# A change to a kernel

A Trainium2 kernel in Tile. Each change is traced through the code before it is run; then its result is given, and at the end why.

## The inputs

From the reference program:

~~~python
D_MODEL = 1024
BATCH = 1
SEQ = 256
DEPTH = 2
N_A = DEPTH // 2
N_B = DEPTH - N_A
CONV_WIDTH = 31
N_HEADS = 8
HEAD_DIM = 64
V_DIM = 2 * HEAD_DIM
QK_WIDTH = 2 * N_HEADS * HEAD_DIM
V_WIDTH = N_HEADS * V_DIM
N_BUCKETS = 32
MAX_DISTANCE = 128
Q_BLOCK = 128
N_EXPERTS = 16
N_GROUPS = 4
EXPERTS_PER_GROUP = N_EXPERTS // N_GROUPS
TOP_K = 2
D_EXPERT = 512
ALPHA = (2.0 * DEPTH) ** 0.25
BETA = (8.0 * DEPTH) ** -0.25
LN_EPS = 1e-5
DEPTH_2 = 1
N_META = 16
SSD_HEAD_DIM = 64
SSD_INNER = D_MODEL
SSD_HEADS = SSD_INNER // SSD_HEAD_DIM
SSD_GROUPS = 2
SSD_STATE = 128
SSD_CONV = 4
CHUNK = 128
SB_HEAD_DIM = 64
SB_WIDTH = D_MODEL
SB_HEADS = SB_WIDTH // SB_HEAD_DIM
MIX_WIDTH = SSD_INNER + SB_WIDTH
D_FF = 256 * ((8 * D_MODEL // 3 + 255) // 256)
FFN_CONV = 3
EPS = 1e-6
XBC_WIDTH = SSD_INNER + 2 * SSD_GROUPS * SSD_STATE
OFF_Z = 0
OFF_XBC = OFF_Z + SSD_INNER
OFF_DT = OFF_XBC + XBC_WIDTH
OFF_Q = OFF_DT + SSD_HEADS
OFF_K = OFF_Q + SB_WIDTH
OFF_V = OFF_K + SB_WIDTH
def setup_inputs(seed=0):
    out = dict(first_inputs(seed))
    for name, value in second_inputs(seed + 1).items():
        if name != "x":
            out[name + "_2"] = value
    return out
def setup_inputs(seed=0):
    import zlib
    import numpy as np
    out = dict(_drawn_inputs(seed))
    spreads = {}
    factors = {'b_subln_g': 2.852, 'ssd_conv_b_2': 6.832, 'ffn_conv_b_2': 8.0}
    for name, (base, spread) in spreads.items():
        noise = np.random.default_rng([zlib.crc32(name.encode()), seed]).standard_normal(out[name].shape)
        drawn = base * np.exp(spread * noise) if base else spread * noise
        out[name] = __import__('jax').numpy.asarray(drawn.astype(out[name].dtype))
    for name, factor in factors.items():
        out[name] = (out[name] * factor).astype(out[name].dtype)
    return out
~~~

## The kernel

This version passes the check below. Parts that the changes do not touch are left out, as marked.

~~~python
import math
from contextlib import ExitStack
import ml_dtypes
import numpy as np
import concourse.bass as bass
import concourse.tile as tile
from concourse import mybir
F32 = mybir.dt.float32
FR = mybir.dt.float32r
BF16 = mybir.dt.bfloat16
I32 = mybir.dt.int32
AF = mybir.ActivationFunctionType
ALU = mybir.AluOpType
AX = mybir.AxisListType
P = 128
D = 1024
KT = D // P
T = 256
TB = T // P
# ... lines 20 to 24 left out
NE = 16
# ... lines 26 to 46 left out
TAPS = 4
# ... lines 48 to 55 left out
COLS = {
    "a": [("b_pw1", 16), ("w_dw", KT * CW), ("b_dw", KT), ("a_g", KT), ("a_b", KT)],
    "m": [("subln_g", 1), ("mix_g0", KT), ("mix_b0", KT), ("ffn_g0", KT), ("ffn_b0", KT), ("mix_g1", KT), ("mix_b1", KT),
          ("router_w", KT * NE), ("groups", NE)],
# ... lines 60 to 62 left out
COL_AT = {}
# ... lines 64 to 68 left out
ROWS = [("b_pw2", D), ("mix_g0", D), ("mix_b0", D), ("ffn_g0", D), ("ffn_b0", D), ("mix_g1", D), ("mix_b1", D),
        ("ffn_post", D), ("router_b", NE), ("dt_bias", 16), ("a_log", 16), ("lam", 256)]
ROW_AT = {}
# ... lines 72 to 76 left out
def shape_constants():
# ... lines 78 to 81 left out
    return {
        "m": {"ident": np.eye(P), "iota": np.broadcast_to(1 + np.arange(CAP), (P, CAP)), "tie": np.broadcast_to(tie.reshape(1, 16), (P, 16))},
# ... lines 84 to 104 left out
CST, CST_AT = {}, {}
# ... lines 106 to 114 left out
def pack(I):
# ... lines 116 to 144 left out
    c["router_w"] = g["router_w"].reshape(KT, P, NE).transpose(1, 0, 2).reshape(P, -1)
    c["groups"] = (np.arange(P)[:, None] % 32 == np.arange(NE)[None, :]).astype(np.float32)
# ... lines 147 to 174 left out
    for l in range(DEPTH):
        us = []
        for p in range(NE // 2):
# ... lines 178 to 198 left out
class Net:
    LAG = LAGS[0]
    def __init__(self, tc, I, out, dbg=None):
        self.tc = tc
        self.nc = tc.nc
        self.I = I
# ... lines 205 to 208 left out
        self.live = []
# ... lines 210 to 214 left out
        self.held = {}
# ... lines 216 to 221 left out
        self.held[name] = pool.tile(list(src.shape), BF16 if name[-1] == "b" else F32, name=name)
        dma(self.held[name], src)
    def col(self, name, j=0, n=1):
        g, at = COL_AT[name]
        return self.held[f"cols_{g}"][:, at + j:at + j + n]
    def cst(self, name):
        g, at, n = CST_AT[name]
        return self.held[f"cst_{g}"][:, at:at + n]
    def row(self, name, pool, tag, late=False):
        at, n = ROW_AT[name]
        t = pool.tile([P, n], F32, tag=tag, name=f"row_{name}")
        src = self.I["rows"]
        (self.load if late else self.nc.scalar.dma_start)(t, bass.AP(tensor=src.tensor, offset=src.offset + at, ap=[[0, P], [1, n]]))
# ... lines 235 to 237 left out
    def bank(self, name):
        return self.ps.tile([P, 512], F32, tag="ps", name=name)
    def pool(self, ctx, name, bufs, side="right", **k):
        return ctx.enter_context(self.tc.tile_pool(name=name, bufs=bufs, side=side, reuse_waits="tile", **k))
    def order(self, phases):
        plan = []
        add = lambda nm, *ix: plan.extend((nm, i, s) for i in ix for s in range(2))
# ... lines 245 to 267 left out
        t = self.rings[ring].tile([P, 1024], F32, tag="unit", name=f"u_{nm}_{i}_{s}")
# ... lines 269 to 294 left out
    def after(self, ins, prev):
        self.tc.add_manual_dep(ins.ins, prev.ins.name, mybir.DependencyInfo(mybir.DependencyClass.NoSync, mybir.DependencyReason.DATA), reason="order")
        return ins
    def expect(self, label, prev, engines=(mybir.EngineType.PE,)):
        self.tc.mark_branch_hint_location(label, "LikelyTaken", engines)
        ends = [b.instructions[-1] for b in self.tc._region_blocks() if len(b.instructions)]
        hint, = [i for i in ends if isinstance(i, mybir.BassTileBranchHintPlaceholder)]
        self.tc.add_manual_dep(hint, prev.ins.name, mybir.DependencyInfo(mybir.DependencyClass.NoSync, mybir.DependencyReason.DATA), reason="order")
# ... lines 303 to 306 left out
    def warm(self, n):
        pw = self.bank("warm")
        for _ in range(n):
            m = self.nc.tensor.matmul(pw, self.warm_b, self.warm_b[:, 0:1].to_broadcast([P, 512]), start=True, stop=True)
            self.tc.keep_in_program_order(m)
    def split_half(self, w, s, lo=None, pin=None):
        nc = self.nc
        w = w[s]
        h = self.wsp.tile([P, 1024], FR, tag="wh", name="wh")
        l = self.wsp.tile([P, 1024], FR, tag="wl", name="wl")
# ... lines 317 to 321 left out
        if lo == "both":
            for eng, c in ((nc.vector, slice(0, 512)), (nc.gpsimd, slice(512, 1024))):
                eng.tensor_tensor(l[:, c], w[:, c], h[:, c].bitcast(F32), ALU.subtract)
        else:
            eng.tensor_tensor(l, w, h.bitcast(F32), ALU.subtract)
# ... lines 327 to 367 left out
    def normalize(self, src, dst, name, table=None):
        nc = self.nc
        mv = self.tiny.tile([P, TB, 2], F32, tag="bnmv", name=f"mv_{name}")
        for tb in range(TB):
# ... lines 372 to 382 left out
        for tb in range(TB):
            c = slice(tb, tb + 1)
            nc.vector.tensor_scalar(dst[tb][:, :512], src[tb][0], mv[:, tb, 0:1], r[:, c], op0=ALU.subtract, op1=ALU.mult)
# ... lines 386 to 388 left out
    def to_fm(self, src, evac, name):
        nc = self.nc
        for i in range(KT // 2):
            bank = self.bank(f"fm_{name}{i}").rearrange("p (j t) -> p j t", j=2)
            for tb in range(TB):
                for j in range(2):
                    nc.tensor.transpose(bank[:, j, tb * P:(tb + 1) * P], src[tb][:, (2 * i + j) * P:(2 * i + j + 1) * P], self.ident)
# ... lines 396 to 458 left out
    def inject(self, name):
        xs = [self.act.tile([P, D], F32, tag=f"xacc{tb}", name=f"inj_{name}{tb}") for tb in range(TB)]
        for tb in range(TB):
# ... lines 462 to 466 left out
    def first_loads(self, between=lambda: None):
# ... lines 468 to 476 left out
        self.ident = self.cst("ident")
        self.rbias = self.row("router_b", self.const, "router_b")
    def rel_bias(self, pool):
# ... lines 480 to 489 left out
        nc.scalar.dma_start(self.vecd, vec.unsqueeze(1).to_broadcast([NH, P, 384]))
# ... lines 491 to 498 left out
    def phase_a(self, late, early, c3):
# ... lines 500 to 503 left out
        xh = a.tile([P, KT, T], FR, tag="ah", name="xh")
        xl = a.tile([P, KT, T], FR, tag="al", name="xl")
# ... lines 506 to 511 left out
        for q in range(4):
            s = slice(2 * q, 2 * q + 2)
# ... lines 514 to 517 left out
            nc.vector.tensor_tensor(xl[:, s], xT[:, s], xh[:, s].bitcast(F32), ALU.subtract)
# ... lines 519 to 524 left out
        AT = [0] + [CONV_SHARED + i * CW for i in range(NPE - 1)]
        hph = e1.tile([P, NPE, PADW + T], FR, name="hph")
        hpl = e1.tile([P, NPE, PADW + T], FR, name="hpl")
        NW = AT[-1] + CW
        wch = e1.tile([P, NW], FR, name="wch")
        wcl = e1.tile([P, NW], F32, name="wcl")
        for at, j, n in ((0, CONV_PE[0], CONV_SHARED), (CONV_SHARED, CONV_PE[1], NW - CONV_SHARED)):
            taps = self.col("w_dw", j * CW, n)
            nc.gpsimd.tensor_copy(wch[:, at:at + n], taps)
            nc.gpsimd.tensor_tensor(wcl[:, at:at + n], taps, wch[:, at:at + n].bitcast(F32), ALU.subtract)
        def diags():
            n = 0
            for i in range(NPE):
                for k in range(0, taps_of(i), TAPS):
                    t = e4.tile([P, 2, TAPS, P], FR, tag="dg", name=f"dg{i}_{k}")
                    at, m = AT[i] + k, min(TAPS, taps_of(i) - k)
                    for s, w in enumerate((wch.bitcast(F32), wcl)):
                        if n < DIAGS or n % 2:
                            for q in range(m):
                                d = nc.scalar.activation(t[:, s, q], self.ident, AF.Copy, scale=w[:, at + q:at + q + 1])
                                if n == 0 and s == 0 and q == 0:
                                    self.tc.keep_in_program_order(d)
                        else:
                            nc.gpsimd.tensor_tensor(t[:, s, :m], self.ident.unsqueeze(1).to_broadcast([P, m, P]),
                                                    w[:, at:at + m].unsqueeze(2).to_broadcast([P, m, P]), ALU.mult)
                    n += 1
                    yield t
        def split_h(j):
            i = CONV_PE.index(j)
            nc.scalar.activation(hph[:, i], hp[:, j], AF.Copy)
            nc.gpsimd.tensor_tensor(hpl[:, i], hp[:, j], hph[:, i].bitcast(F32), ALU.subtract)
# ... lines 556 to 565 left out
        res = [self.act.tile([P, D], F32, tag=f"xacc{tb}", name=f"res{tb}") for tb in range(TB)]
        n = [self.act.tile([P, D], F32, tag=f"x{tb}", name=f"n{tb}") for tb in range(TB)]
        for j in range(KT):
# ... lines 569 to 580 left out
            sg = e2.tile([P, T], F32, tag="sg", name=f"sg{j}")
            nc.scalar.activation(sg, pb[:, 0], AF.Sigmoid, bias=self.col("b_pw1", KT + j))
            nc.vector.scalar_tensor_tensor(hp[:, j, PADW:], pb[:, 1], self.col("b_pw1", j), sg, op0=ALU.add, op1=ALU.mult)
# ... lines 584 to 587 left out
        for tb in range(TB):
            self.load(res[tb], self.I["x"][tb * P:(tb + 1) * P])
        for i, j in enumerate(CONV_PE):
            pc = self.bank(f"cv{j}")[:, :T]
            n_taps = taps_of(i)
            for c in range(0, n_taps, TAPS):
                t = dg.pop(0) if dg else next(dgs)
                for k in range(c, min(c + TAPS, n_taps)):
                    s = slice(k, k + T)
# ... lines 597 to 604 left out
        for tb in range(TB):
            halves.append([self.bank(f"ty{tb}{h}") for h in range(2)])
            for j in range(KT):
                nc.tensor.transpose(halves[tb][j // 4][:, j % 4 * P:(j % 4 + 1) * P], y[:, j, tb * P:(tb + 1) * P], self.ident)
# ... lines 609 to 613 left out
        sh = a.tile([P, KT, T], FR, tag="ah", name="sh")
        sl = a.tile([P, KT, T], FR, tag="al", name="sl")
        def evac(j, pt):
            s = a2.tile([P, T], F32, tag="sil", name=f"sil{j}")
            nc.scalar.activation(s, pt, AF.Silu, bias=self.col("a_b", j), scale=self.col("a_g", j))
            nc.vector.tensor_copy(sh[:, j], s)
            nc.vector.tensor_tensor(sl[:, j], s, sh[:, j].bitcast(F32), ALU.subtract)
        self.to_fm(n, evac, "s")
        for tb in range(TB):
# ... lines 623 to 630 left out
        self.open_ring(c3, "ring4", RING4)
        return res
    def proj_q(self, nm, units, ah, al, done, pp=None, lo=None):
        pp = pp or [[self.bank(f"{nm}_{tb}{nh}") for nh in range(2)] for tb in range(TB)]
        k0 = 0
        for u in units:
            w = self.unit(nm, u)
            hl = {}
            steps = [(kk, tb, nh) for kk in range(2) for tb in range(TB) for nh in range(2)]
            if u == KT // 2 - 1:
                steps.sort(key=lambda x: x[1:])
            for kk, tb, nh in steps:
                if kk not in hl:
                    hl[kk] = self.split_half(w, kk, lo=lo if not k0 else None)
                    k0 += 1
                wh, wl = hl[kk]
                k = 2 * u + kk
                s = slice(nh * 512, nh * 512 + 512)
                t = slice(tb * P, tb * P + P)
                self.mm3(pp[tb][nh], ah[:, k, t], al[:, k, t], wh[:, s], wl[:, s], k == 0, k == KT - 1)
                if k == KT - 1:
                    done(tb, nh, pp[tb][nh])
        return pp
    def mix_rows(self, l, late=True):
        return [self.row(f"mix_{c}{l}", self.yy, t, late) for c, t in (("g", "yh"), ("b", "yl"))]
    def moe(self, l, n, gname, bname, last_rings, rows):
        nc = self.nc
        with ExitStack() as ctx:
            b1 = self.pool(ctx, f"mb1_{l}", 1)
            b2 = self.pool(ctx, f"mb2_{l}", 2)
            self.LAG = LAGS[1]
            self.retire = {r: f"moe{l}" for r in last_rings}
            xacc = n
            xnh, xnl = [], []
            for tb in range(TB):
                xnh.append(self.act.tile([P, D], FR, tag=f"x{tb}", name=f"nh_{l}{tb}"))
                xnl.append(b1.tile([P, D], FR, tag=f"nl{tb}", name=f"nl_{l}{tb}"))
                nc.scalar.activation(xnh[tb], n[tb], AF.Copy)
            g_row, b_row = rows
            x1T = b1.tile([P, KT, T], F32, tag="xe", name=f"x1T{l}")
            def evac(j, pt):
                d = x1T[:, j]
                if j // 2 % 2 == 0:
                    nc.vector.tensor_scalar(d, pt, self.col(gname, j), self.col(bname, j), op0=ALU.mult, op1=ALU.add)
                else:
                    nc.scalar.activation(d, pt, AF.Identity, bias=self.col(bname, j), scale=self.col(gname, j))
            self.to_fm(n, evac, f"x1T{l}")
            lg = self.bank(f"lg{l}")
            for k in range(KT):
                r = slice(32 * (k % 4), 32 * (k % 4) + 32)
                nc.tensor.matmul(lg[r, :T], self.col("router_w", NE * k, 32), x1T[:, k], start=k < 4, stop=k >= 4)
            lgs = b1.tile([P, T], F32, tag="h", name=f"lgs{l}")
            nc.scalar.activation(lgs, lg[:, :T], AF.Copy)
            pa = self.bank(f"aff{l}")
            for tb in range(TB):
                nc.tensor.matmul(pa[:, tb * NE:(tb + 1) * NE], lgs[:, tb * P:(tb + 1) * P], self.col("groups", 0, NE), start=True, stop=True)
            aff = b1.tile([P, TB, NE], F32, name=f"affs{l}")
            nc.scalar.activation(aff, pa[:, :TB * NE].rearrange("p (t e) -> p t e", t=TB), AF.Sigmoid)
# ... lines 689 to 695 stand in the diff
                for tb in range(TB):
# ... lines 697 to 705 stand in the diff
                        c = slice(j * P, (j + 1) * P)
                        for tb in range(TB):
                            sel = st[:, tb].rearrange("p e s -> p (e s)")
                            i0 = nc.tensor.matmul(px[:, k], xnh[tb][:, c], sel, start=tb == 0, stop=False)
                            if g:
                                self.after(i0, self.upped)
                            nc.tensor.matmul(px[:, k], xnl[tb][:, c], sel, start=False, stop=tb == TB - 1)
                        if k:
                            nc.scalar.activation(xe[:, j], px[:, k], AF.Identity, bias=self.col(bname, j), scale=self.col(gname, j))
                        else:
# ... lines 716 to 732 stand in the diff
                self.upped = nc.tensor.matmul(ps[64:128], b, rb, start=first, stop=last)
            def two_halves(i, s, k):
                return [self.half(f"moe{l}", i + e, s).rearrange("p (k n) -> p k n", k=k) for e in range(2)]
            def up(p, q, xe, name):
                ps = self.bank(f"{name}{l}{p}")
                for h in range(2):
                    for s in range(2):
                        wa, wb = two_halves(12 * p + 4 * q + 2 * h, s, 2)
                        for kk in range(2):
                            k = 4 * h + 2 * s + kk
                            o = P * (p % 2)
                            col2(ps, xe[:, k, o:o + 64], xe[:, k, o + 64:o + 128], wa[:, kk], wb[:, kk], k == 0, k == KT - 1)
                return ps
            def combine(yh, yl, sT, p, last=None, tbs=range(TB)):
                pin = (lambda ins: self.after(ins, self.upped)) if last and p < 7 or tbs == [0] else lambda ins: None
                for tb in tbs:
                    for nh in range(2):
                        pc = last[tb][nh] if last else self.bank(f"pc{l}{p}{tb}{nh}")
                        s = slice(nh * 512, nh * 512 + 512)
                        pin(nc.tensor.matmul(pc, sT[:, tb], yh[:, s], start=not last, stop=False))
                        pin(nc.tensor.matmul(pc, sT[:, tb], yl[:, s], start=False, stop=not last or p == 7))
# ... lines 754 to 761 stand in the diff
                self.after(nc.vector.scalar_tensor_tensor(xacc[tb], n[tb], ALPHA, g_row, op0=ALU.mult, op1=ALU.mult), self.taken)
                nc.vector.scalar_tensor_tensor(xacc[tb], b_row, ALPHA, xacc[tb], op0=ALU.mult, op1=ALU.add)
            prev = sums = None
            def split(tb, high, low, eng):
                xh, xl = [self.act.tile([P, D], FR, tag=t, name=f"x{c}_{l}{tb}") for c, t in (("h", high), ("l", low))]
                nc.scalar.activation(xh, xacc[tb], AF.Copy)
                eng.tensor_tensor(xl, xacc[tb], xh.bitcast(F32), ALU.subtract)
                return xh, xl
            def residual(tb, xh, xl):
                for nh in range(2):
                    s = slice(nh * 512, (nh + 1) * 512)
                    nc.tensor.matmul(sums[tb][nh], identr, xh[:, s], start=True, stop=False)
                    nc.tensor.matmul(sums[tb][nh], identr, xl[:, s], start=False, stop=False)
            for p in range(8):
                if p == 7:
                    parts = split(0, "x0", "x1", nc.gpsimd)
                pg = up(p, 0, xe, "pg")
                if p == 7:
                    sums = [[self.bank(f"sum{l}{tb}{nh}") for nh in range(2)] for tb in range(TB)]
                    residual(0, *parts)
# ... lines 782 to 810 stand in the diff
                if p > 1:
                    combine(*prev, sums, range(TB) if p % 2 and p < 7 else [1])
                sT, gc = sg.pop(p)
                py = [self.bank(f"py{l}{p}{nh}") for nh in range(2)]
                for hh in range(2):
                    for kk in range(2):
                        wa, wb = two_halves(12 * p + 8 + 2 * hh, kk, 1)
                        k = 2 * hh + kk
                        for nh in range(2):
                            s = slice(nh * 512, nh * 512 + 512)
                            col2(py[nh], hT[:, k, 0:64], hT[:, k, 64:128], wa[:, 0, s], wb[:, 0, s], k == 0, k == 3)
                yh = self.yy.tile([P, D], FR, tag="yh", name=f"yh{l}{p}")
                yl = self.yy.tile([P, D], FR, tag="yl", name=f"yl{l}{p}")
                for nh in range(2):
                    s = slice(nh * 512, nh * 512 + 512)
                    nc.scalar.activation(yh[:, s], py[nh], AF.Copy, scale=gc)
                    nc.vector.scalar_tensor_tensor(yl[:, s], py[nh], gc, yh[:, s].bitcast(F32), op0=ALU.mult, op1=ALU.subtract)
                prev = (yh, yl, sT, p)
            combine(*prev, sums)
            if f"y{2 * l + 1}0" in self.dbg:
                for tb in range(TB):
                    t = self.act.tile([P, D], F32, tag=f"xacc{tb}", name=f"d_{l}{tb}")
                    for nh in range(2):
                        nc.vector.tensor_copy(t[:, nh * 512:(nh + 1) * 512], sums[tb][nh])
                    self.dump(f"y{2 * l + 1}{tb}", t)
        self.LAG = LAGS[0]
        return [self.act.tile([P, D], F32, tag=f"xacc{tb}", name=f"y_{l}{tb}") for tb in range(TB)], sums
    def rank(self, pool, v, n, name):
        nc = self.nc
        g = v.shape[1]
        vi = v.unsqueeze(2).to_broadcast([P, g, n, n])
        vj = v.unsqueeze(3).to_broadcast([P, g, n, n])
        tie = self.cst("tie").rearrange("p (j i) -> p j i", j=4)[:, :n, :n].unsqueeze(1).to_broadcast([P, g, n, n])
        d = pool.tile([P, g, n, n], F32, tag="h", name=f"rkd_{name}")
        nc.vector.tensor_tensor(d, vi, vj, ALU.subtract)
        nc.vector.tensor_tensor(d, d, tie, ALU.is_ge)
        rk = pool.tile([P, g, n], F32, tag=f"rk{g}", name=f"rk_{name}")
        nc.vector.tensor_reduce(rk, d, AX.X, ALU.add)
        return rk
    def route(self, l, b1, aff):
        nc = self.nc
        t1 = lambda name, shape, dt=F32, tag=None: b1.tile(shape, dt, tag=tag or name, name=f"{name}{l}")
        sel = t1("sel", [P, TB * NG, EG])
        nc.vector.tensor_tensor(sel.rearrange("p (t g) e -> p t (g e)", t=TB), aff, self.rbias.unsqueeze(1).to_broadcast([P, TB, NE]), ALU.add)
        rk = self.rank(b1, sel, EG, f"e{l}")
        top = t1("top", [P, TB * NG, EG])
        nc.vector.scalar_tensor_tensor(sel, rk, 1.5, sel, op0=ALU.is_lt, op1=ALU.mult)
        gs = t1("gs", [P, TB, NG])
        nc.vector.tensor_reduce(gs.rearrange("p t g -> p (t g)"), sel, AX.X, ALU.add)
        nc.vector.tensor_scalar(top, rk, 1.5, None, op0=ALU.is_lt)
        rg = self.rank(b1, gs, NG, f"g{l}")
        mask = t1("mask", [P, TB, NE], tag="sel")
        maskb = t1("maskb", [P, TB, NE], BF16)
        for m in (maskb, mask):
            nc.vector.scalar_tensor_tensor(m.rearrange("p t (g e) -> p (t g) e", g=NG), rg.rearrange("p t g -> p (t g)").unsqueeze(2).to_broadcast([P, TB * NG, EG]),
                                           0.5, top, op0=ALU.is_lt, op1=ALU.mult)
        pp = self.bank(f"pos{l}")
        nc.tensor.matmul(pp[:, 0:16], self.cst("before"), maskb[:, 0], start=True, stop=True)
        nc.tensor.matmul(pp[:, 16:32], self.cst("ones_b"), maskb[:, 0], start=True, stop=False)
        nc.tensor.matmul(pp[:, 16:32], self.cst("before"), maskb[:, 1], start=False, stop=True)
        nc.tensor.matmul(pp[:, 32:48], self.cst("ones_b"), maskb[:, 0], start=True, stop=False)
        nc.tensor.matmul(pp[:, 32:48], self.cst("ones_b"), maskb[:, 1], start=False, stop=True)
        nmf = t1("nmf", [P, 1])
        nc.vector.tensor_reduce(nmf, pp[:, 32:48], AX.X, ALU.max)
        nmax = t1("nmax", [P, 1], I32)
        nc.vector.tensor_copy(nmax, nmf)
        posm = t1("posm", [P, TB, NE])
        nc.vector.scalar_tensor_tensor(posm, pp[:, 0:32].rearrange("p (t e) -> p t e", t=TB), 1.0, mask, op0=ALU.add, op1=ALU.mult)
        self.warm(W["pos"][l])
        gates = t1("gates", [P, TB, NE])
        nc.vector.tensor_tensor(gates, aff, mask, ALU.mult)
        gsum = t1("gsum", [P, TB])
        nc.vector.tensor_reduce(gsum, gates, AX.X, ALU.add)
        nc.vector.reciprocal(gsum, gsum)
        nc.vector.tensor_tensor(gates, gates, gsum.unsqueeze(2).to_broadcast([P, TB, NE]), ALU.mult)
        return posm, nmax, gates
    def overflow(self, l, b1, xnh, xnl, identr, gname, bname, posm, gates, nmax, xacc):
        nc, tc = self.nc, self.tc
        units = self.I[f"moe{l}"]
        def chunk(p, i, kk):
            w = self.yy.tile([P, D], F32, tag="yl", name="ovw")[:, :512]
            nc.sync.dma_start(w, units[bass.ds(p * 12 + i, 1), :, kk * 512:(kk + 1) * 512].rearrange("o p n -> p (o n)"))
            return w
        count = nc.values_load(nmax[0:1, 0:1], min_val=0, max_val=T)
        with tc.If(count > CAP, label=f"over{l}"):
            gov = b1.tile([P, TB, NE], F32, tag="top", name=f"gov{l}")
            nc.vector.scalar_tensor_tensor(gov, posm, CAP + 0.5, gates, op0=ALU.is_gt, op1=ALU.mult)
            for tb in range(TB):
                xT = b1.tile([P, KT, P], F32, tag="xe", name="ovx")
                for h in range(2):
                    pt = self.bank("ovt").rearrange("p (k s) -> p k s", k=4)
                    for k in range(4):
                        j = 4 * h + k
                        c = slice(j * P, (j + 1) * P)
                        nc.tensor.matmul(pt[:, k], xnh[tb][:, c], identr, start=True, stop=False)
                        nc.tensor.matmul(pt[:, k], xnl[tb][:, c], identr, start=False, stop=True)
                        nc.vector.tensor_scalar(xT[:, j], pt[:, k], self.col(gname, j), self.col(bname, j), op0=ALU.mult, op1=ALU.add)
                with tc.For_i(0, NE // 2) as p:
                    for s in range(2):
                        pq = []
                        for q in range(2):
                            ps = self.bank(f"ov{q}")
                            for k in range(KT):
                                nc.tensor.matmul(ps, xT[:, k], chunk(p, 4 * q + 2 * (k // 4) + s, k % 4), start=k == 0, stop=k == KT - 1)
                            pq.append(ps)
                        hh = self.yy.tile([P, 2, DE], F32, tag="yh", name="ovh")
                        h, hT = hh[:, 0], hh[:, 1].rearrange("p (k s) -> p k s", k=4)
                        nc.scalar.activation(h, pq[0], AF.Silu)
                        nc.vector.tensor_tensor(h, h, pq[1], ALU.mult)
                        pt = self.bank("ovt").rearrange("p (k s) -> p k s", k=4)
                        for k in range(4):
                            nc.tensor.transpose(pt[:, k], h[:, k * P:(k + 1) * P], self.ident)
                        nc.vector.tensor_copy(hT, pt)
                        for nh in range(2):
                            ps = self.bank("ovy")
                            for k in range(4):
                                nc.tensor.matmul(ps, hT[:, k], chunk(p, 8 + 2 * (k // 2) + s, 2 * (k % 2) + nh), start=k == 0, stop=k == 3)
                            x = xacc[tb][:, nh * 512:(nh + 1) * 512]
                            nc.vector.scalar_tensor_tensor(x, ps, gov[:, tb, s:s + 1], x, op0=ALU.mult, op1=ALU.add)
                    sh = b1.tile([P, NE - 2], F32, tag="sel", name="ovsh")
                    nc.vector.tensor_copy(sh, gov[:, tb, 2:])
                    nc.vector.tensor_copy(gov[:, tb, :NE - 2], sh)
    def attention(self, n, c3):
# ... lines 934 to 938 left out
        if self.vecd is None:
# ... lines 940 to 946 left out
        xh = ex.tile([P, KT, T], FR, name="cxh")
        xl = ex.tile([P, KT, T], FR, name="cxl")
        def evac(j, pt):
            t = e4.tile([P, 384], F32, tag="e", name=f"xt{j}")[:, :T]
            self.moved = nc.scalar.activation(t, pt, AF.Identity, bias=self.col("ffn_b0", j), scale=self.col("ffn_g0", j))
            nc.vector.tensor_copy(xh[:, j], t)
            (nc.gpsimd if j in (1, 3, 5) else nc.vector).tensor_tensor(xl[:, j], t, xh[:, j].bitcast(F32), ALU.subtract)
# ... lines 954 to 962 left out
        xacc = n
        def dense(nm, u, done):
# ... lines 965 to 975 left out
            if nm == "wk":
                done(slice(0, 2), pb)
        V = [e1.tile([P, D], F32, name=f"V{tb}") for tb in range(TB)]
        def values(nh):
            pp = [self.bank(f"wv{nh}{tb}") for tb in range(TB)]
            for u in range(2):
                w = self.unit("wv", 2 * nh + u)
                for s in range(2):
                    wh, wl = [t.rearrange("p (k m) -> p k m", k=2) for t in self.split_half(w, s)]
                    for kk in range(2):
                        k = 4 * u + 2 * s + kk
                        for tb in range(TB):
                            t = slice(tb * P, tb * P + P)
# ... lines 989 to 1002 left out
        def scores(u, kt, qt):
            bt = bias(u)
            pbs = {}
            for b in range(2):
                for hh in range(2):
                    pbs[hh, b] = self.bank(f"sc{u}{hh}{b}")
                for q in range(2):
                    for hh in range(2):
                        r = slice(64 * hh, 64 * hh + 64)
# ... lines 1012 to 1019 left out
            for b in range(2):
                for hh in range(2):
# ... lines 1022 to 1026 left out
                    nc.vector.tensor_reduce(m[:, 0:1], e[:, :256], AX.X, ALU.max, negate=True)
                    nc.vector.tensor_reduce(m[:, 1:2], e[:, 256:], AX.X, ALU.max, negate=True)
# ... lines 1029 to 1031 left out
            for hh in range(2):
# ... lines 1033 to 1035 left out
                for i, s in enumerate((slice(0, 256), slice(256, 384))):
# ... lines 1037 to 1041 left out
        def flipped(u, ps):
            pTs = []
            for hh in range(2):
                pt = self.bank(f"pT{u}{hh}")
                for i in range(3):
                    nc.tensor.transpose(pt[:, i * P:(i + 1) * P], ps[hh][:, i * P:(i + 1) * P], self.ident)
                pT = e2.tile([P, 384], F32, tag="pT", name=f"pTs{u}{hh}")
                nc.scalar.activation(pT, pt[:, :384], AF.Copy)
                pTs.append(pT)
            return pTs
        def attend(u, pTs):
            po = self.bank(f"av{u}").rearrange("p (q h d) -> p q h d", q=2, h=2)
            for hh in range(2):
                pT = pTs[hh]
                vs = slice((2 * u + hh) * P, (2 * u + hh + 1) * P)
# ... lines 1057 to 1066 left out
            nc.vector.tensor_tensor(o.rearrange("p q h d -> p (q h) d"), po.rearrange("p q h d -> p (q h) d"),
                                    r.unsqueeze(2).to_broadcast([P, 4, P]), ALU.mult)
            return o
        def finish(u, o):
            pt = self.bank(f"oT{u}").rearrange("p (h t) -> p h t", h=2)
            for hh in range(2):
                for q in range(2):
                    nc.tensor.transpose(pt[:, hh, q * P:(q + 1) * P], o[:, q, hh], self.ident)
            s = slice(2 * u, 2 * u + 2)
            nc.scalar.activation(oh[:, s], pt, AF.Copy, scale=gl)
            nc.vector.scalar_tensor_tensor(ol[:, s], pt, gl, oh[:, s].bitcast(F32), op0=ALU.mult, op1=ALU.subtract)
        kq = project(0)
        self.tc.keep_in_program_order(nc.vector.tensor_tensor(lpp, lp[:, :, 0], lp[:, :, 1], ALU.mult))
        nc.vector.tensor_reduce(le, lpp, AX.X, ALU.add)
        nc.scalar.activation(le, le, AF.Exp)
        nc.vector.tensor_tensor(nlam, le[:, 1:2], le[:, 0:1], ALU.subtract)
# ... lines 1083 to 1086 left out
        for tb in range(TB):
            self.tc.keep_in_program_order(nc.vector.scalar_tensor_tensor(xacc[tb], n[tb], ALPHA, g_row, op0=ALU.mult, op1=ALU.mult))
            nc.vector.scalar_tensor_tensor(xacc[tb], b_row, ALPHA, xacc[tb], op0=ALU.mult, op1=ALU.add)
        oh = a.tile([P, NH, T], FR, tag="coh", name="coh")
        ol = a.tile([P, NH, T], FR, tag="col", name="col")
# ... lines 1092 to 1108 left out
        add = lambda tb, nh, pp: nc.vector.tensor_tensor(
            xacc[tb][:, nh * 512:(nh + 1) * 512], pp, xacc[tb][:, nh * 512:(nh + 1) * 512], ALU.add)
# ... lines 1111 to 1122 left out
        self.norm_rows(xacc, "l1", AF.Sigmoid)
        late.close()
        self.open_ring(c3, "ring4", RING4)
        return xacc
    def second(self, n):
        tc, nc = self.tc, self.nc
        self.flush()
        with ExitStack() as ctx:
# ... lines 1131 to 1139 left out
            xih = e1.tile([P, KT, L], FR, tag="xih", name="xih")
            xil = e1.tile([P, KT, L], FR, tag="xil", name="xil")
# ... lines 1142 to 1145 left out
    def tile_p(self, wh, wl, pb, rh, rl, at, n):
        wh, wl = [t.rearrange("p (k m) -> p k m", k=KT) for t in (wh, wl)]
        for k in range(KT):
            self.mm3(pb, wh[:, k], wl[:, k], rh[:, k, at:at + n], rl[:, k, at:at + n], k == 0, k == KT - 1)
    def mixer(self, ctx, n, hT, xih, xil, e1):
# ... lines 1151 to 1170 left out
        def evac(j, pt):
            self.moved = nc.scalar.activation(hT[:, j, NMETA:], pt, AF.Identity, bias=self.col("fin_b", j), scale=self.col("fin_g", j))
            nc.vector.tensor_scalar(xih[:, j], hT[:, j], self.col("mix_pre", j), None, op0=ALU.mult)
            nc.vector.scalar_tensor_tensor(xil[:, j], hT[:, j], self.col("mix_pre", j), xih[:, j].bitcast(F32), op0=ALU.mult, op1=ALU.subtract)
# ... lines 1175 to 1192 left out
        wdh = s1.tile([P, KT, 16], FR, name="wdh")
        wdl = s1.tile([P, KT, 16], FR, name="wdl")
        wd = self.col("w_dt", 0, KT * 16).rearrange("p (k n) -> p k n", k=KT)
        nc.vector.tensor_copy(wdh, wd)
        nc.vector.tensor_tensor(wdl, wd, wdh.bitcast(F32), ALU.subtract)
        def dense(done, at=0, n=L, nm="win", rhs=None):
# ... lines 1199 to 1208 left out
            self.tile_p(wh, wl, pb, rh, rl, at, n)
# ... lines 1210 to 1231 left out
        def vtrans(j):
            pv = self.bank(f"vt{j}")
            for b, at in enumerate(ROWS_AT):
                nc.tensor.transpose(pv[:, b * P:(b + 1) * P], vfs[j][:, at:at + P], self.ident)
            nc.scalar.activation(VT[:, :, j * P:(j + 1) * P], pv[:, :3 * P].rearrange("p (b d) -> p b d", b=3), AF.Copy)
        st = {}
# ... lines 1238 to 1241 left out
        def rms_h():
# ... lines 1243 to 1248 left out
            for c, at in enumerate(ROWS_AT):
                mm(pm[:, L + c:L + c + 1], sqa[:, at:at + P], self.cst("mean")[:, 0:1], start=True, stop=True)
# ... lines 1251 to 1255 left out
        def ssd_dt():
# ... lines 1257 to 1264 left out
            for c, at in enumerate(ROWS_AT):
                nc.tensor.transpose(pd[:, c * SH:(c + 1) * SH], df[:, at:at + P], self.ident[:SH, :SH])
            x, u, s, q = f3("dtx"), f3("dtu"), f3("dts"), f3("dtq")
            v = nc.vector
            v.tensor_tensor(x, pd[:, :3 * SH].rearrange("p (c h) -> p c h", c=3), st["rt"].unsqueeze(2).to_broadcast([P, 3, SH]), ALU.mult)
            v.tensor_tensor(x, x, db.unsqueeze(1).to_broadcast([P, 3, SH]), ALU.add)
# ... lines 1271 to 1274 left out
        def ssd_dt2():
# ... lines 1276 to 1287 left out
            v.tensor_tensor(dt, dt, self.cst("last").unsqueeze(2).to_broadcast([P, 3, SH]), ALU.mult)
            v.scalar_tensor_tensor(Adt, dt, -1.0, al.unsqueeze(1).to_broadcast([P, 3, SH]), op0=ALU.mult, op1=ALU.mult)
# ... lines 1290 to 1313 left out
        def btrans():
            pb = self.bank("pBT").rearrange("p (c g n) -> p c g n", c=2, g=2)
            for c in range(2):
                for g in range(2):
                    nc.tensor.transpose(pb[:, c, g], BC[:, g, c * P:(c + 1) * P], self.ident)
            nc.scalar.activation(BT, pb, AF.Copy)
        def cbmat():
            for g in range(2):
                pc = self.bank(f"pcb{g}")[:, :NM]
                for at, (q, w) in zip(ROWS_AT, QC):
                    mm(pc[:, q:q + w], BC[:, g, at:at + P], BC[:, 2 + g, q + M0:q + M0 + w], start=True, stop=True)
# ... lines 1325 to 1328 left out
        def xtrans(j):
            px = self.bank(f"pxs{j}")
            for c, at in enumerate(ROWS_AT):
                nc.tensor.transpose(px[:, c * P:(c + 1) * P], xs[:, j, at:at + P], self.ident)
            s = slice(j * P, (j + 1) * P)
            hs = slice(2 * j, 2 * j + 2)
            nc.vector.tensor_tensor(Xdt[:, :, s].rearrange("p c (h d) -> p c h d", h=2), px[:, :3 * P].rearrange("p (c h d) -> p c h d", c=3, h=2),
                                    dt[:, :, hs].unsqueeze(3).to_broadcast([P, 3, 2, 64]), ALU.mult)
        def xdecay(j):
            s = slice(j * P, (j + 1) * P)
            hs = slice(2 * j, 2 * j + 2)
            for c in range(2):
                nc.gpsimd.tensor_tensor(Xdd[c][:, s].rearrange("p (h d) -> p h d", h=2), Xdt[:, c, s].rearrange("p (h d) -> p h d", h=2),
                                        dec[:, c, hs].unsqueeze(2).to_broadcast([P, 2, 64]), ALU.mult)
        prev = [self.act.tile([P, D], F32, tag=f"xacc{c}", name=f"prev{c}") for c in range(2)]
        def states(g):
            s = slice(512 * g, 512 * g + 512)
# ... lines 1346 to 1348 left out
            nc.scalar.activation(prev[0][:, s], ps[0], AF.Copy)
            v3 = lambda t: t.rearrange("p (h d) -> p h d", h=8)
            nc.vector.tensor_tensor(v3(prev[1][:, s]), v3(ps[0]), cdec[:, 8 * g:8 * g + 8].unsqueeze(2).to_broadcast([P, 8, 64]), ALU.mult)
            nc.vector.tensor_tensor(prev[1][:, s], ps[1], prev[1][:, s], ALU.add)
        tiles = [(8, BC[:, 0]), (9, BC[:, 1]), (10, BC[:, 2]), (11, BC[:, 3])] + [(t, xs[:, t]) for t in range(KT)]
# ... lines 1354 to 1370 left out
        for t in range(21):
            if t == 20:
                dense(qkdone(0, 0), at=M0, n=NM)
            elif t < 3:
# ... lines 1375 to 1377 left out
                elif t == 2:
# ... lines 1379 to 1389 left out
        oh = s1.tile([P, KT, NM], FR, name="soh")
        ol = s1.tile([P, KT, NM], FR, name="sol")
# ... lines 1392 to 1398 left out
        def ssd_head(h):
# ... lines 1400 to 1405 left out
            if i == 0:
                yd[j] = self.bank(f"yd{j}")
                for c, (q, w) in enumerate(QC[1:]):
                    mm(yd[j][:, q + YO:q + YO + w], prev[c][:, j * P:(j + 1) * P], BC[:, 2 + g, q + M0:q + M0 + w], start=True, stop=True)
                eA = s2.tile([P, W2], F32, tag="eA", name=f"eA{j}")
                for e in range(2):
                    r = slice(64 * e, 64 * e + 64)
# ... lines 1413 to 1426 left out
        nones = s1.tile([P, P], FR, name="nones_r")
        nc.vector.tensor_copy(nones, self.cst("nones"))
        ntri = s1.tile([P, P], FR, name="ntri_r")
        nc.vector.tensor_copy(ntri, self.cst("ntri"))
        zs, ws = {}, {}
        parts = e1.tile([P, KT, NM], FR, tag="mixT", name="zparts").rearrange("p k n -> p (k n)")[:, :4 * NZ].rearrange("p (h s n) -> p h s n", h=2, s=2)
        def sb_scores(j):
            qT, kT = qk[j, 0], qk[j, 1]
            add = dict(start=False, stop=True, skip_group_check=True)
            rows = [slice(64 * i, 64 * i + 64) for i in range(2)]
            z2 = [self.bank(f"z{2 * j + i}") for i in range(2)]
            for at, (q, w), n in zip(ROWS_AT, ((0, N1), (N1, N2), (N1 + N2, N3)), (0, P - M0, 2 * P - M0)):
                for z, r in zip(z2, rows):
                    mm(z[:, q:q + w], kT[r, at:at + P], qT[r, n:NM], **(add if q else dict(start=True, stop=True)))
            out = []
            for i, z in enumerate(z2):
# ... lines 1443 to 1454 left out
                nc.vector.tensor_tensor(el, e, eh.bitcast(F32), ALU.subtract)
                out.append((eh, el))
            return out
        def sb_sum(h, e):
# ... lines 1459 to 1464 left out
            for x in e:
                mm(z[:, N1 - N2:N1 + N2].rearrange("p (r n) -> p r n", r=2)[:, :, N2 - N3:], nones, x[:, N1 + N2:].unsqueeze(1).to_broadcast([P, 2, N3]), **add)
            w = ws[h] = s2.tile([P, NZ], F32, tag="zw", name=f"zw{h}")
            nc.scalar.activation(w, z[:, :NZ], AF.Exp)
        def sb_out(j):
            po = self.bank(f"sbo{j}")[:, :NM]
            for c, (q, at, n) in enumerate(((0, 0, N1), (P - M0, N1, N2), (2 * P - M0, N1 + N2, N3))):
                for i in range(2):
                    h = 2 * j + i
                    mm(po[64 * i:64 * i + 64, q:NM], VT[:, c, h * 64:h * 64 + 64], ws[h][:, at:at + n], start=c == 0, stop=c == 2)
            nc.scalar.activation(oh[:, j], po, AF.Copy, scale=self.col("sb_g", j))
            nc.vector.scalar_tensor_tensor(ol[:, j], po, self.col("sb_g", j), oh[:, j].bitcast(F32), op0=ALU.mult, op1=ALU.subtract)
# ... lines 1477 to 1482 left out
        def zdone(j):
            def done(pb):
                if pb is not None:
# ... lines 1486 to 1493 left out
        for j in range(KT):
# ... lines 1495 to 1498 left out
            for i in range(2):
                if j < KT - 1:
                    dense(qkdone(j + 1, i), **({} if i else dict(at=M0, n=NM)))
                else:
                    dense(zraw(i), at=M0, n=NM)
                if i:
                    ssd_out(j, Ms)
                elif j:
# ... lines 1507 to 1514 left out
        dense(late.append, at=M0, n=NM)
# ... lines 1516 to 1518 left out
        for j in range(KT):
            if j < 3:
                zdone(j)(late[0] if j == 2 else None)
            else:
                dense(zdone(j), at=M0, n=NM)
# ... lines 1524 to 1528 left out
        for j in range(KT):
# ... lines 1530 to 1533 left out
            nc.vector.scalar_tensor_tensor(yl[:, j], y[:, j], self.col("ssd_g", j), yh[:, j].bitcast(F32), op0=ALU.mult, op1=ALU.subtract)
# ... lines 1535 to 1556 left out
    def ffn(self, hT, mixT, e1):
        nc = self.nc
        with ExitStack() as ctx:
# ... lines 1560 to 1562 left out
            xh = e1.tile([P, KT, L], FR, tag="xih", name="fxh")[:, :, :NM]
            xl = e1.tile([P, KT, L], FR, tag="xil", name="fxl")[:, :, :NM]
# ... lines 1565 to 1585 left out
            def back(tb, h):
                pt = self.bank(f"hm{tb}{h}")
# ... lines 1588 to 1677 left out
    I = {}
    for name, v in arrays.items():
        I[name] = nc.dram_tensor(f"in_{name}", v.shape, mybir.dt.from_np(v.dtype), kind="ExternalInput").ap()
# ... lines 1681 to 1685 left out
~~~

## The check

Each version is built for the chip and then run in the instruction-level simulator with its race detector on. The run must end, and the outputs must be finite and agree with the reference within bounds. A version can fail by a data race, a semaphore race, a deadlock, NaN or inf, wrong values, a read of memory that it has not written, or a refusal by the build. The simulator fills memory that was never written with NaN and refuses most reads of bytes that still belong to an earlier tile. Tile gives a tile its slot at its first write; tiles of one tag take their slots in the order in which the code first writes them, while other ready work may be reordered; a deadlock over slots is found when the kernel is built.

## Change 1, to the kernel above

~~~diff
--- before.py
+++ after.py
@@ -689,7 +689,13 @@
             self.warm(W["lg"])
             for tb in range(TB):
                 self.tc.keep_in_program_order(nc.vector.tensor_tensor(xnl[tb], n[tb], xnh[tb].bitcast(F32), ALU.subtract))
+            idg = b1.tile([P, TB, P + 2 * NE], FR, name=f"idg{l}")
+            identr = idg[:, 0, :P]
+            nc.gpsimd.tensor_copy(idg[:, :, :P], self.ident.unsqueeze(1).to_broadcast([P, TB, P]))
             posm, nmax, gates = self.route(l, b1, aff)
+            gate_hl = idg[:, :, P:].rearrange("p t (e s) -> p t e s", s=2)
+            nc.vector.tensor_copy(gate_hl[:, :, :, 0], gates)
+            nc.vector.tensor_tensor(gate_hl[:, :, :, 1], gates, gate_hl[:, :, :, 0].bitcast(F32), ALU.subtract)
             sTs = b1.tile([P, 2, TB, P], FR, tag="sT", name=f"sT{l}")
             def select(g):
                 st = b1.tile([P, TB, 4, CAP], FR, tag="S", name=f"S{l}{g}")
@@ -697,9 +703,10 @@
                     nc.vector.tensor_tensor(st[:, tb], self.cst("iota").unsqueeze(1).to_broadcast([P, 4, CAP]),
                                             posm[:, tb, 4 * g:4 * g + 4].unsqueeze(2).to_broadcast([P, 4, CAP]), ALU.is_equal)
                 return st
-            def gather(g, st):
-                xe = b1.tile([P, KT, 2 * P], F32, tag="xe", name=f"xe{l}{g}")
-                for i in range(KT // 2):
+            def gather(g, st, steps=range(KT // 2), xe=None):
+                if xe is None:
+                    xe = b1.tile([P, KT, 2 * P], F32, tag="xe", name=f"xe{l}{g}")
+                for i in steps:
                     px = self.bank(f"px{l}{g}{i}").rearrange("p (k s) -> p k s", k=2)
                     for k in range(2):
                         j = 2 * i + k
@@ -716,17 +723,17 @@
                             self.taken = nc.vector.tensor_scalar(xe[:, j], px[:, k], self.col(gname, j), self.col(bname, j), op0=ALU.mult, op1=ALU.add)
                 return xe
             def slots(p, st):
-                pt = self.bank(f"pst{l}{p}")
+                pt = self.bank(f"pst{l}{p}")[:, :TB * (P + 2 * NE)].rearrange("p (t s) -> p t s", t=TB)
                 sT = sTs[:, p % 2]
                 q = 2 * (p % 2)
                 gc = b2.tile([P, 1], F32, tag="gc", name=f"gc{l}{p}")
                 for tb in range(TB):
-                    nc.tensor.transpose(pt[:, tb * P:(tb + 1) * P], st[:, tb, q:q + 2].rearrange("p e s -> p (e s)").bitcast(F32), self.ident)
+                    nc.tensor.matmul(pt[:, tb], st[:, tb, q:q + 2].rearrange("p e s -> p (e s)"), idg[:, tb], start=True, stop=True)
+                nc.vector.tensor_copy(sT, pt[:, :, :P])
                 for e in range(2):
-                    for tb in range(TB):
-                        nc.tensor.matmul(pt[64 * e:64 * e + 64, TB * P:TB * P + 1], st[:, tb, q + e].bitcast(F32), gates[:, tb, 2 * p + e:2 * p + e + 1], start=tb == 0, stop=tb == TB - 1)
-                nc.vector.tensor_copy(sT, pt[:, :TB * P].rearrange("p (t s) -> p t s", t=TB))
-                nc.vector.tensor_copy(gc, pt[:, TB * P:TB * P + 1])
+                    r = slice(64 * e, 64 * e + 64)
+                    at = P + 4 * p + 2 * e
+                    nc.vector.tensor_reduce(gc[r], pt[r, :, at:at + 2], AX.XY, ALU.add)
                 return sT, gc
             def col2(ps, a, b, ra, rb, first, last):
                 nc.tensor.matmul(ps[0:64], a, ra, start=first, stop=last)
@@ -754,8 +761,6 @@
                         if not last:
                             nc.vector.tensor_tensor(xacc[tb][:, s], pc, xacc[tb][:, s], ALU.add)
             st = select(0)
-            identr = b1.tile([P, P], FR, name=f"identr{l}")
-            nc.vector.tensor_copy(identr, self.ident)
             self.preload(AF.Silu)
             xe = gather(0, st)
             for tb in range(TB):
@@ -782,29 +787,34 @@
                     parts = split(1, "xacc0", "x0", nc.vector)
                 if p == 1:
                     self.expect(f"over{l}", self.upped)
+                    combine(*prev)
                 if p > 1:
                     sg[p] = slots(p, st)
                 pu = up(p, 1, xe, "pu")
                 if p == 7:
                     residual(1, *parts)
+                if p % 2 and p < 7:
+                    st = select(p // 2 + 1)
+                if p == 1:
+                    self.overflow(l, b1, xnh, xnl, identr, gname, bname, posm, gates, nmax, xacc)
                 h = b1.tile([P, DE], F32, tag="h", name=f"h{l}{p}")
                 nc.scalar.activation(h, pg, AF.Silu)
                 if p == 7:
                     self.preload("natural_log_exp_and_others")
                 nc.vector.tensor_tensor(h, h, pu, ALU.mult)
                 if p == 0:
-                    sg = {q: slots(q, st) for q in range(2)}
+                    sg = {0: slots(0, st)}
                 elif p % 2 and p < 7:
-                    st = select(p // 2 + 1)
-                    if p == 1:
-                        combine(*prev)
-                        self.overflow(l, b1, xnh, xnl, identr, gname, bname, posm, gates, nmax, xacc)
-                    xe = gather(p // 2 + 1, st)
+                    xe = gather(p // 2 + 1, st, range(3 if p == 1 else 4))
                 else:
                     combine(*prev, sums, [0])
                 pt = self.bank(f"pht{l}{p}").rearrange("p (k s) -> p k s", k=4)
                 for k in range(4):
                     nc.tensor.transpose(pt[:, k], h[:, k * P:(k + 1) * P], self.ident)
+                if p == 0:
+                    sg[1] = slots(1, st)
+                elif p == 1:
+                    gather(1, st, range(3, 4), xe)
                 hT = b1.tile([P, 4, P], F32, tag="h", name=f"hT{l}{p}")
                 nc.scalar.activation(hT[:, 0:2], pt[:, 0:2], AF.Copy)
                 nc.vector.tensor_copy(hT[:, 2:4], pt[:, 2:4])
~~~

### Trace

1. Hunks in order.
 - Hunk 1 replaces `identr` with `idg`, FR [128, 2, 160]. The identity sits in columns 0..127. Gates sit in columns 128..159 as high/low pairs, through `gate_hl`.
 - Hunk 2 gives `gather` the arguments `steps` and `xe`.
 - Hunk 3 rewrites `slots`: one FR matmul of 160 columns per tb, one copy to `sT`, and two half-partition reduces into `gc`.
 - Hunk 4 deletes the old `identr`.
 - Hunk 5 reorders the loop: `combine(*prev)` moves before `pu`, `select` and `overflow` move before `h`, `slots(1)` moves after the p=0 transposes, and gather(1) is split 3+1 around the p=1 transposes. Tags touched are ps, xe, S, h, gc, top, sel, yh, yl.

2. `idg` writers. `nc.gpsimd.tensor_copy(idg[:, :, :P], ...)` writes 0..127 for both tb, from `ident` in SBUF, so GpSimd touches no PSUM. `gate_hl` is `idg[:, :, P:]`, [128, 2, 32] viewed as [128, 2, 16, 2]. `nc.vector.tensor_copy(gate_hl[:, :, :, 0], gates)` writes the even columns and the subtract writes the odd ones. `gates` is [128, 2, 16], so shapes match. All 160 columns are written before `slots(0)` at p=0, and every writer outputs FR, so no unrounded producer feeds an FR matmul. The subtract reads the high part through `.bitcast(F32)` at equal element size. Two engines write one tile, but Tile tracks those accesses and orders any it considers overlapping. Nothing is unwritten.

3. Is the gate column right? `NE` is 16 and the expert is 2p+e, so its pair starts at P + 2(2p+e) = P + 4p + 2e, which is `at`. For p=0, e=0 it is 128; for p=3, e=1 it is 142; for p=7, e=1 it is 158, with slice 158:160, the last pair. Rows 0..63 of the output are slots of `st` expert q, rows 64..127 of q+1, with q = 2(p%2). For p=3, q=2 in group 1 gives experts 6 and 7, as required. The index is exact.

4. Is the sum right? Output [slot, col] = sum over tokens of st[token, slot] * idg[token, col]. With one-hot `st`, columns 0..127 form the transposed selector. `tensor_reduce(gc[r], pt[r, :, at:at + 2], AX.XY, ALU.add)` sums 2 tb by 2 parts, meaning high+low over both token blocks. The old code accumulated the two tb in PSUM, so the result is the same up to the rounding of the low part. An empty slot gives 0 in both forms.

5. PSUM layout. 2 * 160 = 320 fp32 fits the 512 of one bank, and each matmul output lies inside that bank. The second `start=True` clears has_written bits of the whole bank. By the Trainium skill's PSUM page only bits are cleared, not data, and no later matmul accumulates on tb=0's columns. `start=True, stop=True` makes each group complete. Vector reads have one PSUM input each, and output partitions start at 0 and 64, matching the input's. The [64, 1] output holds one value per partition, which suits reducing both free dims. The operands `st` (FR) and `idg` (FR) agree in type.

6. `identr = idg[:, 0, :P]` serves `residual` as stationary and `overflow` as moving operand. It is a dense 128-column row, FR as before. It is defined before both uses, and no later write touches it. The size grows from 512 to 1280 bytes per partition, 768 more; the total cannot be formed because the pool limits are not printed.

7. p=0 by hand. `sg = {0: slots(0, st)}`, then h transposes, then `sg[1] = slots(1, st)`, then hT. `sg.pop(0)` finds key 0. `sTs[:, 0]` and `[:, 1]` are written separately. Tag h has one buffer: hT takes it after the transposes of h, and `slots(1)` in between uses no h tile. gc has two buffers, filled by gc0 and gc1.

8. p=1 by hand. `pg`, `expect`, `combine(*prev)` with prev = p0: four pc banks, each drained into xacc by the vector add. Then `pu` reads xe0. Then `select(1)` takes the single S slot: the old `st` was last read by `slots(1)` at p=0, so it can be released. Then `overflow`, then h, gather steps 0..2, transposes, gather step 3, hT. `sg.pop(1)` succeeds.

9. Does `overflow` before h starve the banks? pg and pu are read by h, which is traced after the If, but those reads do not depend on the If. Slots come from a free pool, and at p=7 `sums` holds four banks while pu, pht and py keep being allocated. Of the 8 banks, some serve ov0, ov1, ovt and ovy inside the branch. This likely closes with the PSUM size.

10. Other tags in `overflow`. `ovx` takes tag xe: xe0's last reader is `pu`, traced before the If, so it frees. xe1 is first written after the If, in gather. `ovw` and `ovh` use yl and yh; the p0 tiles were last read by the earlier combine, and yh1 comes after. The top and sel tiles of `route` are finished. In trace order no h-tag tile is live across the branch now, and none is asked for inside.

11. xacc values. The ALPHA writes stand before the loop, combine(0) adds, then the branch adds. The later combines follow. Order among adds changes nothing beyond what was there.

12. Split gather. In `gather(1, st, range(3, 4), xe)` the returned tile is ignored, but it is the same object, so `xe` stays bound. Steps 0..2 fill j=0..5 and step 3 fills j=6, 7. `up(2, 0, xe)` reads all eight afterwards. p=3 and 5 use range(4). `self.after(i0, self.upped)` points at pu's last matmul, already traced, so no cycle arises.

13. Middle and last trips. At p=2 `slots(2)` writes `sTs[:, 0]`, whose reader was combine(0) in p=1. At p=3 `sTs[:, 1]` was read by combine(1), both halves during p=2. At p=7 `select` is skipped, `combine(*prev, sums, [0])` runs in the else branch, then [1], as before. For p=0 the else branch is not reached. p=1's skipped combine is the one moved up, so every p combines once.

14. Weighing. No fault follows from the printed lines. The riskiest new access is the set of banks held by pg and pu around `self.overflow(...)`, likely closed by free-pool allocation. The unclosed residue is 768 bytes of SBUF. The forecast is that the version passes.

Verdict before the run: it passes the check (chance of passing: 84 in 100).

### Result

The version passed the check.

## Why change 1 passed

A near version deadlocked:

~~~text
DeadlockException: Deadlock detected!
Tile u_moe0_36_0_2551 (needed by I-2552, InstDMACopy from kernel.py::269) is waiting for a slot of tag 'unit' of pool 'ring4' (bufs=4); all of that tag's slots are held by u_moe0_16_1_1745, u_moe0_17_1_1747, u_moe0_18_0_1749, u_moe0_19_0_1751.
Tile S02_2898 (needed by I-2899, InstTensorTensor from kernel.py::703) is waiting for a slot of tag 'S' of pool 'mb1_0' (bufs=1); all of that tag's slots are held by S01_2570.
Tile ovx_2102 (needed by I-2099, BassTileConditionalBlock from kernel.py::898) is waiting for a slot of tag 'xe' of pool 'mb1_0' (bufs=1); all of that tag's slots are held by xe00_1875.
[cut]
~~~

From that version to this one (the hunks that bear on the fault; 4 others are left out):

~~~diff
--- before.py
+++ after.py
@@ -788,5 +787,6 @@
                     parts = split(1, "xacc0", "x0", nc.vector)
                 if p == 1:
-                    self.overflow(l, b1, xnh, xnl, identr, gname, bname, posm, gates, nmax, xacc)
+                    self.expect(f"over{l}", self.upped)
+                    combine(*prev)
                 if p > 1:
                     sg[p] = slots(p, st)
@@ -794,4 +794,8 @@
                 if p == 7:
                     residual(1, *parts)
+                if p % 2 and p < 7:
+                    st = select(p // 2 + 1)
+                if p == 1:
+                    self.overflow(l, b1, xnh, xnl, identr, gname, bname, posm, gates, nmax, xacc)
                 h = b1.tile([P, DE], F32, tag="h", name=f"h{l}{p}")
                 nc.scalar.activation(h, pg, AF.Silu)
~~~

The rule comes from the code and the build message: `b1` has one buffer per tag, and `overflow` asks for tag `xe` through `name="ovx"` inside `tc.If`. `xe0` must therefore have had its last read before that block. At p=1 the last read is `pu = up(p, 1, xe, "pu")`.

The near version called `self.overflow(...)` before that `up`. Its build said that `ovx_2102` "is waiting for a slot of tag 'xe'", held by `xe00_1875`. The reads of `pu` come behind the block, so the block waits for a release that itself stands behind the block. The `unit` and `S02_2898` lines likely follow from this; the message is cut and does not say so.

This version puts `self.overflow(...)` after `pu` and before `xe = gather(p // 2 + 1, st, range(3 if p == 1 else 4))`. The slot is free when `ovx` asks, and `xe1` takes it only after the block.

The printed hunk also puts `combine(*prev)` ahead of the block; where the near version had it is not printed. That ends the reads of the p=0 `yh` and `yl` before `ovh` and `ovw` ask for those tags. Whether placing it behind the block would deadlock by itself is not shown, and neither is the buffer count of `self.yy`.

On a chip. No chip run of this version is shown, and a pass in the simulator leaves that open.

The trace in hindsight. The forecast was right. Step 10 decided it: `xe0`'s last reader `pu` is traced before the If, and `xe1` is first written after it. The near version's message shows that this was the fragile place.

The recounted figures hold: 320 fp32 in a bank, `at` = 128, 142 and 158, 768 added bytes, and one combine for each p.

Step 9's "Of the 8 banks" rests on an unprinted `ps` buffer count. Step 14 ranked the banks held by `pg` and `pu` as the riskiest access, while the near run points to the `xe` slot. The pass settles the doubts about banks and the 768 bytes of space for this build.

To carry over. When a Tile conditional block is moved, list each single-buffer tag it allocates inside and check that the previous tile of that tag has its last read before the block and that the next one is first written after it.
